# A change to a kernel

A Trainium2 kernel in raw Bass. Each change is traced through the code before it is run; then its result is given, and at the end why.

## The inputs

From the reference program:

~~~python
D_MODEL = 1024
BATCH = 1
SEQ = 256
DEPTH = 1
CONV_CH = 512
CONV_WIDTH = 31
N_HEADS = 8
HEAD_DIM = 64
ATTN_W = N_HEADS * HEAD_DIM
MOBA_BLOCK = 256
MOBA_TOPK = 3
Q_CHUNK = 128
N_EXPERTS = 32
TOP_K = 4
D_FF = D_MODEL
SWIGLU_LIMIT = 7.0
SWIGLU_ALPHA = 1.702
MOE_ROWS = 256
N_IN = 2 * CONV_CH + 3 * ATTN_W + 2 * D_MODEL
EPS = 1e-6
kernel_name = "hybrid_conformer_moba_moe_block"
_drawn_inputs = setup_inputs
def setup_inputs(seed: int = 0) -> dict:
    key = jax.random.key(seed)
    ks = jax.random.split(key, 20)
    L, D, C, A, E, F = DEPTH, D_MODEL, CONV_CH, ATTN_W, N_EXPERTS, D_FF
    n = jax.random.normal
    f32 = jnp.float32
    return {
        "x": n(ks[0], (BATCH, SEQ, D), f32),
        "norm1_g": 1.0 + 0.01 * n(ks[1], (L, D), f32),
        "w_in": n(ks[2], (L, D, N_IN), f32) * D ** -0.5,
        "b_gates": 0.01 * n(ks[3], (L, 2 * D), f32),
        "conv_dw": n(ks[4], (L, CONV_WIDTH, C), f32) * CONV_WIDTH ** -0.5,
        "conv_dw_b": 0.01 * n(ks[5], (L, C), f32),
        "conv_ln_g": 1.0 + 0.01 * n(ks[6], (L, C), f32),
        "conv_ln_b": 0.01 * n(ks[7], (L, C), f32),
        "w_conv_out": n(ks[8], (L, C, D), f32) * C ** -0.5,
        "q_norm_g": 1.0 + 0.01 * n(ks[9], (L, HEAD_DIM), f32),
        "k_norm_g": 1.0 + 0.01 * n(ks[10], (L, HEAD_DIM), f32),
        "w_attn_out": n(ks[11], (L, A, D), f32) * A ** -0.5,
        "w_out": n(ks[12], (L, D, D), f32) * D ** -0.5,
        "norm2_g": 1.0 + 0.01 * n(ks[13], (L, D), f32),
        "w_router": n(ks[14], (L, D, E), f32) * D ** -0.5,
        "b_router": 0.01 * n(ks[15], (L, E), f32),
        "w_up_gate": n(ks[16], (L, E, D, 2 * F), f32) * D ** -0.5,
        "b_up_gate": 0.01 * n(ks[17], (L, E, 2 * F), f32),
        "w_down": n(ks[18], (L, E, F, D), f32) * F ** -0.5,
        "b_down": 0.01 * n(ks[19], (L, E, D), f32),
    }
def setup_inputs(seed=0):
    import zlib
    import numpy as np
    out = dict(_drawn_inputs(seed))
    spreads = {}
    factors = {'norm1_g': 2.987,
     'b_gates': 8.0,
     'conv_dw_b': 8.72,
     'conv_ln_g': 68.217,
     'conv_ln_b': 76.35,
     'q_norm_g': 22.674,
     'k_norm_g': 8.0,
     'b_router': 10.332,
     'b_up_gate': 25.768,
     'b_down': 95.153,
     'norm2_g': 12.052}
    for name, (base, spread) in spreads.items():
        noise = np.random.default_rng([zlib.crc32(name.encode()), seed]).standard_normal(out[name].shape)
        drawn = base * np.exp(spread * noise) if base else spread * noise
        out[name] = __import__('jax').numpy.asarray(drawn.astype(out[name].dtype))
    for name, factor in factors.items():
        out[name] = (out[name] * factor).astype(out[name].dtype)
    return out
~~~

## The kernel

This version passes the check below. Parts that the changes do not touch are left out, as marked.

~~~python
import concourse.bass as bass
from concourse import mybir
from contextlib import ExitStack
F32 = mybir.dt.float32
F32R = mybir.dt.float32r
I32 = mybir.dt.int32
U32 = mybir.dt.uint32
ALU = mybir.AluOpType
ACT = mybir.ActivationFunctionType
AX = mybir.AxisListType
P = 128
T = 256
MT = T // P
D = 1024
KD = D // P
CC = 512
KC = CC // P
TAPS = 31
HEADS = 8
HD = 64
E = 32
TOPK = 4
FF = 1024
LIMIT = 7.0
ALPHA = 1.702
EPS = 1e-6
SLOTS = 64
MAX_TILES = T // SLOTS
ITEMS = TOPK * T // SLOTS + E + 1
T_FIRST, T_EXPERT, T_TILE, T_ORDER = 0, E + 1, E + 1 + ITEMS, E + 1 + 2 * ITEMS
TABLE = T_ORDER + E
WIDE_FIRST, WIDE_EVERY = 3, 4
GROUPS = 9
FAR = 1e30
def hybrid_block(nc, x, norm1_g, w_in, b_gates, conv_dw, conv_dw_b, conv_ln_g, conv_ln_b, w_conv_out,
# ... lines 36 to 38 left out
    with ctx:
        def sb(name, shape, dt=F32):
            return ctx.enter_context(nc.sbuf_tensor(name, shape, dt))
        def sem(name):
            return ctx.enter_context(nc.semaphore(name))
        def sb_placed(name, columns):
            t = sb(name, [P, columns])
            return t, nc.sbuf_base - 4 * columns
        UP_EVEN, EVEN_AT = sb_placed("up_even", KD * 2 * FF)
        UP_ODD, ODD_AT = sb_placed("up_odd", KD * 2 * FF)
        DOWN, DOWN_AT = sb_placed("down", KD * D)
        up = [r[:, :].rearrange("p (k n) -> p k n", k=KD) for r in (UP_EVEN, UP_ODD)]
        down = DOWN[:, :].rearrange("p (k n) -> p k n", k=KD)
        REG_H = sb("reg_h", [P, 2048])
        REG_U = sb("reg_u", [P, 2048])
        REG_E, E_AT = sb_placed("reg_e", 4096)
        REG_R = sb("reg_r", [P, 1152])
        slots = [REG_E[:, :], DOWN[:, 0:4096], DOWN[:, 4096:8192]]
        def part(name, at, column, n):
            return nc.alloc_sbuf_tensor_at(name, [P, n], F32R, offset=at + 4 * column)
        w_lo = [part("w_lo0", E_AT, 0, 4096), part("w_lo1", DOWN_AT, 0, 4096), part("w_lo2", DOWN_AT, 4096, 4096)]
        w_hi = [part("w_hi0", EVEN_AT, 0, 4096), part("w_hi1", EVEN_AT, 4096, 4096)]
        u_r = [part(n, EVEN_AT, 8192 + 2048 * i, 2048)[:, :].rearrange("p (k t) -> p k t", k=KD)
               for i, n in enumerate(("u_hi", "u_lo"))]
        ao_r = [part(n, ODD_AT, 10240 + 1024 * i, 1024)[:, :].rearrange("p (k t) -> p k t", k=KC)
# ... lines 64 to 66 left out
        def tmp(at, n, **kw):
            v = UP_ODD[:, at:at + n]
            return v.rearrange("p (a b) -> p a b", **kw) if kw else v
        gates = tmp(0, 4096, a=16)
        junk = tmp(2048, 1024)
# ... lines 72 to 83 left out
        kT = tmp(14336, 1024, a=KC)
        pT = [tmp(15360 + 384 * i, 384, a=3) for i in range(2)]
        prod = sq[:, 0:2, :]
        hx = REG_H[:, :].rearrange("p (m d) -> p m d", m=MT)
        uT = REG_U[:, :].rearrange("p (k t) -> p k t", k=KD)
        mixT = uT
        u2T = uT
        u2 = REG_E[:, 0:2048].rearrange("p (m d) -> p m d", m=MT)
        bup = REG_E[:, 2048:3072]
        rows = REG_R[0:46, 512:640]
        dwr = REG_R[0:TAPS, 0:512]
        sc = [REG_R[:, 384 * i:384 * i + 384] for i in range(3)]
        junk2 = REG_R[:, 0:1024]
        eq = REG_R[:, 512:768].rearrange("p (m j e) -> p m j e", m=MT, j=TOPK)
        eqg = REG_R[:, 768:1024].rearrange("p (m j e) -> p m j e", m=MT, j=TOPK)
        trow = REG_R[0:1, 640:640 + ITEMS]
        past = REG_R[0:E, 1024:1024 + ITEMS]
        ACT_A, ACT_B, ACT_C, YR = [REG_H[:, 512 * i:512 * i + 512] for i in range(4)]
        actT = REG_U[:, 0:512].rearrange("p (i s) -> p i s", i=4)
        XT = REG_R[:, 0:512].rearrange("p (k s) -> p k s", k=KD)
        hot = REG_R[:, 512:640].rearrange("p (m s) -> p m s", m=MT)
        hotg = REG_R[:, 640:896].rearrange("p (m s) -> p m s", m=MT)
        outs = UP_EVEN[:, 0:2048].rearrange("p (m d) -> p m d", m=MT)
        bdown = sb("bdown", [E, D])
        gT = sb("gates_t", [E, T])
        wr = sb("wr", [P, KD, E])
        ident = sb("ident", [P, P])
        tri = sb("tri", [P, P])
        ones = sb("ones", [P, P])
        iota = sb("iota", [P, T])
        par = sb("par", [P, 46])
        dwT = sb("dwT", [P, KC, TAPS])
# ... lines 116 to 128 left out
        gt4 = sb("gt4", [P, MT, TOPK])
        gate = sb("gate", [P, MT, E])
        msk = sb("msk", [P, MT, E])
        pos = sb("pos", [P, MT, E])
        tcol = sb("tcol", [E, 3])
        wide = sb("wide", [E, 1])
        key = sb("key", [E, 4])
        turn = sb("turn", [E, 1])
        before = sb("before", [E, E])
# ... lines 138 to 142 left out
        pick = sb("pick", [P, E])
        half_of = sb("half_of", [P, P])
        gcur = sb("gcur", [P, MT])
        gslot = sb("gslot", [P, 1])
        bias_r = sb("bias_r", [P, 2, 512], F32R)
        sel = sb("sel", [P, P], F32R)
# ... lines 149 to 153 left out
        bank = [ctx.enter_context(nc.psum_tensor(f"bank{i}", [P, 512], F32)) for i in range(8)]
        HG, HL, GA, YB = bank[0:4]
        S_BANKS, T_BANK, O_BANK = bank[4:6], bank[6], bank[7]
        PAR_BANK, RSTD_BANK = bank[4:6]
# ... lines 158 to 171 left out
        pool_const, qk_scaled, p_scaled = sem("pool_const"), sem("qk_scaled"), sem("p_scaled")
        act_step, dve_step, pool_step = sem("act_step"), sem("dve_step"), sem("pool_step")
# ... lines 174 to 182 left out
        ss2, std2, u2_ready, u2T_ready, v0_ready, expg, tab_ready, gTf, gT_ready, cum_ready = [
            sem(n) for n in ("ss2", "std2", "u2_ready", "u2T_ready", "v0_ready", "expg", "tab_ready", "gTf", "gT_ready", "cum_ready")]
# ... lines 185 to 188 left out
        hot_ready, gathered, xt_ready, hotT_full, scattered, hotT_ready = [
            sem(n) for n in ("hot_ready", "gathered", "xt_ready", "hotT_full", "scattered", "hotT_ready")]
# ... lines 191 to 197 left out
        win = w_in.rearrange("(k p) n -> p k n", p=P)
        stream = [(win[:, :, 512 * i:512 * i + 512], slots[i % 3].rearrange("p (k n) -> p k n", k=KD))
                  for i in range(GROUPS)]
        ATT_W, CONV_W, OUT_W = GROUPS, GROUPS + 1, GROUPS + 2
# ... lines 202 to 206 left out
        for half in range(2):
            stream.append((wout[:, :, 512 * half:512 * half + 512],
                           slots[(OUT_W + half) % 3].rearrange("p (k n) -> p k n", k=KD)))
        def w_parts(i):
            k = stream[i][1].shape[1]
            return [t[:, :].rearrange("p (k n) -> p k n", k=k) for t in (w_hi[i % 2], w_lo[i % 3])]
        def half_cols(w, b):
            n = w.shape[2] // 2
            return w[:, :, b * n:(b + 1) * n]
        def arrived(eng, i):
            eng.wait_ge(slot_in[i % 3], 16 * (i // 3 + (1 if i % 3 else 0)))
        U_XT = 0
        U_G = U_XT + 4
        def group_use(i, b):
            b += 2 * i
            return U_G + b + (b > 15) + (b > 16)
        U_MEAN, U_VAR = U_G + 16, U_G + 18
        U_ATT = U_G + 2 * GROUPS + 2
        U_CONV = U_ATT + 4
        U_OUT = U_CONV + 4
        U_U2T = U_OUT + 4
        U_LOG = U_U2T + 4
        U_TAB = U_LOG + 1
        U_GT = U_TAB + 1
        U_WIDE = U_GT + 1
        U_KEYS = U_WIDE + 1
        U_TURN = U_KEYS + 1
        U_ENDS = U_TURN + 1
        U_ITEMS = U_ENDS + 1
        SCORES = 2
        EXPS = SCORES + 1
        LAST_USE = [group_use(i, 1) for i in range(GROUPS)] + [U_ATT + 3, U_CONV + 3, U_OUT + 1, U_OUT + 3]
        def full(eng, u):
            eng.wait_ge(bank_full[u % 4], u // 4 + 1)
        def freed(eng, u):
            eng.wait_ge(bank_free[u % 4], u // 4 + 1)
        def used(eng, i):
            full(eng, LAST_USE[i])
        @block.sync
        def _(sp):
            for m in range(MT):
                sp.dma_start(hx[:, m, :], x[m * P:(m + 1) * P, :]).then_inc(x_in[m], 16)
            sp.dma_start(dwr, conv_dw).then_inc(par_in, 16)
            sp.dma_start(rows[16:32, :], b_gates.rearrange("(r c) -> r c", c=P)).then_inc(par_in, 16)
            for r, src in ((44, q_norm_g), (45, k_norm_g)):
                sp.dma_start(rows[r:r + 1, :].rearrange("r (h d) -> r h d", h=2),
                             src.rearrange("(r h d) -> r h d", r=1, h=1).to_broadcast([1, 2, HD])).then_inc(par_in, 16)
            def load_up(par_, c, e):
                sp.dma_start(up[par_][:, c, :], w_up_gate[e, c * P:(c + 1) * P, :]).then_inc(up_in[par_][c], 16)
            def load_down(c, e):
                sp.dma_start(down[:, 2 * c:2 * c + 2, :],
                             w_down[e, 2 * c * P:(2 * c + 2) * P, :].rearrange("(r p) n -> p r n", p=P)
                             ).then_inc(down_in[c], 16)
# ... lines 260 to 290 left out
            load_up(1, 4, 1)
            sp.wait_ge(cum_ready, 1)
            with sp.Fori(1, E // 2 - 1) as pair:
                for a in range(2):
# ... lines 295 to 311 left out
            def last_up(t, need):
                for c in range(KD):
                    sp.wait_ge(up_done[c], need)
                    sp.dma_start(up[t % 2][:, c, :],
                                 w_up_gate[bass.ds(expert[t], 1), c * P:(c + 1) * P, :].rearrange("e p n -> p (e n)")
                                 ).then_inc(up_in[t % 2][c], 16)
            def last_down(t, need):
                for c in range(4):
                    sp.wait_ge(down_done[c], need)
                    sp.dma_start(down[:, 2 * c:2 * c + 2, :],
                                 w_down[bass.ds(expert[t], 1), 2 * c * P:(2 * c + 2) * P, :].rearrange(
                                     "e (r p) n -> p (e r) n", p=P)).then_inc(down_in[c], 16)
# ... lines 324 to 334 left out
        def _(pool):
# ... lines 336 to 338 left out
            nc.gpsimd.affine_select(out=ident[:], in_=ones[:], compare_op=ALU.is_equal, fill=0.0,
                                    base=0, pattern=[[-1, P]], channel_multiplier=1).then_inc(pool_const, 1)
            nc.gpsimd.affine_select(out=tri[:], in_=ones[:], compare_op=ALU.is_gt, fill=0.0,
                                    base=0, pattern=[[1, P]], channel_multiplier=-1).then_inc(pool_const, 1)
            nc.gpsimd.iota(iota[:], [[1, T]], base=0, channel_multiplier=0,
                           allow_small_or_imprecise_dtypes=True).then_inc(pool_const, 1)
            nc.gpsimd.iota(dist[:, 0:P], [[-1, P]], base=0, channel_multiplier=1,
                           allow_small_or_imprecise_dtypes=True).then_inc(pool_step, 1)
# ... lines 347 to 349 left out
            nc.gpsimd.affine_select(out=dist[:, 0:P], in_=dist[:, 0:P], compare_op=ALU.is_ge, fill=FAR,
                                    base=0, pattern=[[-1, P]], channel_multiplier=1).then_inc(pool_const, 1)
            nc.gpsimd.affine_select(out=dist[:, P:3 * P], in_=dist[:, P:3 * P], compare_op=ALU.is_ge, fill=FAR,
                                    base=P, pattern=[[-1, T]], channel_multiplier=1).then_inc(pool_const, 1)
            nc.gpsimd.memset(hp, 0.0).then_inc(pool_const, 1)
            nc.gpsimd.iota(exp_col[:, 1:2], [[0, 1]], base=0, channel_multiplier=1,
                           allow_small_or_imprecise_dtypes=True).then_inc(expert_const, 1)
            nc.gpsimd.iota(exp_col[:, 2:3], [[0, 1]], base=0, channel_multiplier=-1,
                           allow_small_or_imprecise_dtypes=True).then_inc(expert_const, 1)
            pool.wait_ge(expert_const, 2)
            nc.gpsimd.tensor_scalar(later[:], exp_col[:, 1:2], 2.0, None, ALU.is_ge).then_inc(expert_const, 1)
            nc.gpsimd.memset(half_of[:], 0.0).then_inc(pool_step, 1)
            pool.wait_ge(pool_step, 5)
            for q in range(4):
                pool.wait_ge(pool_const, 6 + 2 * q)
                nc.gpsimd.tensor_copy(pick[q * E:(q + 1) * E, :], ident[0:E, 0:E]).then_inc(pool_const, 1)
                c = (q % 2) * SLOTS
                pool.wait_ge(pool_const, 7 + 2 * q)
                nc.gpsimd.memset(half_of[q * E:(q + 1) * E, c:c + SLOTS], 1.0).then_inc(pool_const, 1)
            pool.wait_ge(pool_const, 14)
            for i in range(1, len(stream)):
                hi, lo = w_parts(i)
# ... lines 372 to 378 left out
            pool.wait_ge(bias_hi, 1)
            nc.gpsimd.tensor_tensor(bias_r[SLOTS:P], b2[SLOTS:P], bias_r[SLOTS:P].bitcast(F32), ALU.subtract).then_inc(bias_ready, 1)
        @block.scalar
        def _(act):
            steps = [0]
            def step(ins):
                steps[0] += 1
                ins.then_inc(act_step, 1)
                act.wait_ge(act_step, steps[0])
            for r, src, n in ((0, norm1_g, 8), (8, norm2_g, 8), (32, conv_dw_b, 4), (36, conv_ln_g, 4), (40, conv_ln_b, 4)):
                act.dma_start(rows[r:r + n, :], src.rearrange("(r c) -> r c", c=P)).then_inc(par_in, 16)
            act.wait_ge(pool_const, 1)
            step(nc.scalar.activation(st[:, 2:3], epst[:], ACT.Sqrt))
            for m in range(MT):
# ... lines 393 to 401 left out
            def weights_high(i, b):
                arrived(act, i)
                nc.scalar.activation(half_cols(w_parts(i)[0], b), half_cols(stream[i][1], b), ACT.Identity).then_inc(w_hi_ready, 1)
# ... lines 405 to 437 left out
            def gate_bank(b, func):
                u = group_use(5, b)
                full(act, u)
                for c in range(2):
                    k = 2 * b + c
                    ins = nc.scalar.activation(gates[:, k, :], bank[u % 4][:, c * T:(c + 1) * T], func, bias=bgc[:, k:k + 1])
                ins.then_inc(bank_free[u % 4], 1)
# ... lines 445 to 502 left out
            for m in range(MT):
                nc.scalar.activation(u2[:, m, :], hx[:, m, :], ACT.Identity, scale=st[:, 6 + m:7 + m]).then_inc(u2_ready, 1)
            act.wait_ge(v0_ready, 1)
            for m in range(MT):
                ins = nc.scalar.activation(gt4[:, m, :], top[:, m, 0:TOPK], ACT.Exp, bias=st[:, 16 + m:17 + m],
                                           accum_out=st[:, 18 + m:19 + m])
            ins.then_inc(expg, 1)
            act.wait_ge(cum_ready, 1)
            items = act.value_load(cum[0:1, E:E + 1], min_val=1, max_val=ITEMS - 1)
            with act.Fori(0, items) as n:
# ... lines 513 to 528 left out
        def _(dve):
            steps = [0]
            def done(ins):
                steps[0] += 1
                ins.then_inc(dve_step, 1)
                return steps[0]
            def step(ins):
                dve.wait_ge(dve_step, done(ins))
            nc.vector.memset(ys[:].bitcast(F32), 0.0).then_inc(y_ready, 1)
            nc.vector.memset(hotT[:].bitcast(F32), 0.0).then_inc(hotT_ready, 1)
# ... lines 539 to 556 left out
            nc.vector.tensor_tensor(u_r[1], uT, u_r[0].bitcast(F32), ALU.subtract).then_inc(u_lo_ready, 1)
            dve.wait_ge(pool_const, 6)
            for b in range(2):
                for u in (U_G + b, U_G + 2 + b):
# ... lines 561 to 588 left out
            for j in range(4):
                i, m = divmod(j, 2)
                dve.wait_ge(qkT_full, j + 1)
                nc.vector.tensor_scalar((qT, kT)[i][:, :, m * P:(m + 1) * P], bank[4 + j][:].rearrange("p (a b) -> p a b", a=4),
                                        (qg, kg)[i], None, ALU.mult).then_inc(qkT_ready, 1)
            def attention_low(c):
                dve.wait_ge(o_hi, c + 1)
                nc.vector.tensor_tensor(ao_r[1][:, c, :], O_BANK[:, 0:T], ao_r[0][:, c, :].bitcast(F32), ALU.subtract).then_inc(o_read, 1)
            for h in range(HEADS + 1):
                if h < HEADS:
# ... lines 599 to 603 left out
                    nc.vector.scalar_tensor_tensor(s, dist, -slope * HD ** 0.5, S_BANKS[h % 2][:, 0:384],
                                                   ALU.mult, ALU.add).then_inc(s_read, 1)
                    dve.wait_ge(s_read, h + 1)
                    done(nc.vector.reduce_max(mx[:, h % 2, 0:1], s[:, 0:P], AX.X))
                    step(nc.vector.reduce_max(mx[:, h % 2, 1:2], s[:, P:3 * P], AX.X))
                    nc.vector.tensor_scalar(nmx[:, h % 2, :], mx[:, h % 2, :], -HD ** -0.5, None, ALU.mult).then_inc(nmx_ready, 1)
                if h >= 1:
                    g = h - 1
# ... lines 612 to 614 left out
                    s = sc[g % 3]
                    nc.vector.tensor_scalar(s[:, 0:P], s[:, 0:P], rsm[:, g % 2, 0:1], None, ALU.mult).then_inc(p_scaled, 1)
                    nc.vector.tensor_scalar(s[:, P:3 * P], s[:, P:3 * P], rsm[:, g % 2, 1:2], None, ALU.mult).then_inc(p_scaled, 1)
                if h < HEADS:
                    taps(*[early_taps + (TAPS - early_taps) * (h + i) // HEADS for i in range(2)])
# ... lines 620 to 623 left out
            nc.vector.scalar_tensor_tensor(xc, bank[U_MEAN % 4][:, 0:T].unsqueeze(1).to_broadcast([P, KC, T]), -1.0 / CC, cv,
                                           ALU.mult, ALU.add).then_inc(bank_free[U_MEAN % 4], 1)
            freed(dve, U_MEAN)
            nc.vector.tensor_tensor(sq, xc, xc, ALU.mult).then_inc(sqr_ready, 1)
# ... lines 628 to 646 left out
            def mix_low(b):
                dve.wait_ge(mix_hi, b + 1)
                m = slice(2 * b, 2 * b + 2)
                nc.vector.tensor_tensor(u_r[1][:, m, :], mixT[:, m, :], u_r[0][:, m, :].bitcast(F32), ALU.subtract).then_inc(mix_lo, 1)
            for b in range(4):
# ... lines 652 to 655 left out
                nc.vector.tensor_tensor(prod, bank[u % 4][:].rearrange("p (a b) -> p a b", a=2),
                                        gates[:, 2 * b:2 * b + 2, :], ALU.mult).then_inc(bank_free[u % 4], 1)
                freed(dve, u)
                freed(dve, U_ATT + b)
                nc.vector.tensor_tensor(mixT[:, 2 * b:2 * b + 2, :], mixT[:, 2 * b:2 * b + 2, :], prod, ALU.add).then_inc(mix_ready, 1)
                if b >= 1:
                    mix_low(b - 1)
            mix_low(3)
            def add_to_h(n, m):
                u = U_OUT + 2 * n + m
                full(dve, u)
                hs = hx[:, m, n * 512:(n + 1) * 512]
                nc.vector.tensor_tensor(hs, hs, bank[u % 4][:], ALU.add).then_inc(bank_free[u % 4], 1)
            for m in range(MT):
                add_to_h(0, m)
            for m in range(MT):
                add_to_h(1, m)
                for b in range(2):
                    u = U_U2T + 2 * m + b
                    full(dve, u)
                    nc.vector.tensor_tensor(u2T[:, 4 * b:4 * b + 4, m * P:(m + 1) * P],
                                            bank[u % 4][:].rearrange("p (a b) -> p a b", a=4),
                                            g2c[:, 4 * b:4 * b + 4].unsqueeze(2).to_broadcast([P, 4, P]),
                                            ALU.mult).then_inc(bank_free[u % 4], 1)
            dve.wait_ge(std2, 1)
            nc.vector.reciprocal(st[:, 6:8], st[:, 14:16]).then_inc(rstd2, 1)
            dve.wait_ge(rstd2, 1)
            full(dve, U_LOG)
            dve.wait_ge(small_in, 48)
            for m in range(MT):
                ins = nc.vector.scalar_tensor_tensor(lg[:, m, :], bank[U_LOG % 4][:, m * E:(m + 1) * E], st[:, 6 + m:7 + m],
                                                     brt[:], ALU.mult, ALU.add)
            ins.then_inc(bank_free[U_LOG % 4], 1)
            freed(dve, U_LOG)
            for m in range(MT):
                last = done(nc.vector.max(top[:, m, :], lg[:, m, :]))
            dve.wait_ge(dve_step, last)
            nc.vector.tensor_scalar(st[:, 16:18], top[:, :, 0], -1.0, None, ALU.mult).then_inc(v0_ready, 1)
            for m in range(MT):
                last = done(nc.vector.max_index(topi[:, m, :], top[:, m, :], lg[:, m, :]))
            dve.wait_ge(dve_step, last)
            step(nc.vector.tensor_copy(topf[:], topi[:]))
            full_shape = [P, MT, TOPK, E]
            step(nc.vector.tensor_tensor(eq, iota[:, 0:E].unsqueeze(1).unsqueeze(1).to_broadcast(full_shape),
                                         topf[:, :, 0:TOPK].unsqueeze(3).to_broadcast(full_shape), ALU.is_equal))
            nc.vector.tensor_reduce(msk[:], eq.rearrange("p m j e -> p m e j"), AX.X, ALU.add).then_inc(tab_ready, 1)
            dve.wait_ge(expg, 1)
            step(nc.vector.reciprocal(st[:, 18:20], st[:, 18:20]))
            step(nc.vector.tensor_tensor(gt4[:], gt4[:], st[:, 18:20].unsqueeze(2).to_broadcast([P, MT, TOPK]), ALU.mult))
            step(nc.vector.tensor_tensor(eqg, eq, gt4[:].unsqueeze(3).to_broadcast(full_shape), ALU.mult))
            nc.vector.tensor_reduce(gate[:], eqg.rearrange("p m j e -> p m e j"), AX.X, ALU.add).then_inc(gTf, 1)
            full(dve, U_TAB)
            tb = bank[U_TAB % 4]
            cn = tb[0:E, 2 * E:2 * E + 1]
            step(nc.vector.tensor_scalar(tcol[:, 0:1], cn, float(SLOTS), 1.0, ALU.is_gt, ALU.add))
            dve.wait_ge(expert_const, 3)
            nc.vector.tensor_scalar(wide[:], cn, float(SLOTS), later[:], ALU.is_gt, ALU.mult).then_inc(wide_ready, 1)
            step(nc.vector.scalar_tensor_tensor(tcol[:, 1:2], cn, 2.0 * SLOTS, tcol[:, 0:1], ALU.is_gt, ALU.add))
            step(nc.vector.scalar_tensor_tensor(exp_col[:, 0:1], cn, 3.0 * SLOTS, tcol[:, 1:2], ALU.is_gt, ALU.add))
            dve.wait_ge(tab_ready, 1)
            nc.vector.scalar_tensor_tensor(pos[:], tb[:, 0:2 * E].rearrange("p (m e) -> p m e", m=MT), 1.0, msk[:],
                                           ALU.add, ALU.mult).then_inc(bank_free[U_TAB % 4], 1)
            full(dve, U_WIDE)
            w = bank[U_WIDE % 4][0:E, 0:1]
            step(nc.vector.scalar_tensor_tensor(key[:, 0:1], exp_col[:, 1:2], -2.0, w, ALU.add, ALU.subtract))
            step(nc.vector.tensor_scalar(key[:, 1:2], w, float(WIDE_EVERY), WIDE_FIRST + 0.5, ALU.mult, ALU.add))
            step(nc.vector.tensor_scalar(key[:, 2:3], key[:, 1:2], key[:, 0:1], wide[:], ALU.subtract, ALU.mult))
            nc.vector.tensor_tensor(key[:, 3:4], key[:, 2:3], key[:, 0:1], ALU.add).then_inc(bank_free[U_WIDE % 4], 1)
            full(dve, U_GT)
            nc.vector.tensor_copy(gT[:], bank[U_GT % 4][0:E, 0:T]).then_inc(bank_free[U_GT % 4], 1)
            freed(dve, U_WIDE)
            full(dve, U_KEYS)
            step(nc.vector.tensor_scalar(before[:], bank[U_KEYS % 4][0:E, 0:E], key[:, 3:4], None, ALU.is_lt))
            step(nc.vector.tensor_reduce(turn[:], before[:], AX.X, ALU.add))
            nc.vector.tensor_scalar(at_turn[:], iota[0:E, 0:E + 1], turn[:], None, ALU.is_equal).then_inc(bank_free[U_KEYS % 4], 1)
            full(dve, U_TURN)
            nc.vector.tensor_copy(by_turn[:], bank[U_TURN % 4][0:E, 0:2]).then_inc(bank_free[U_TURN % 4], 1)
            full(dve, U_ENDS)
            nc.vector.tensor_scalar(past, iota[0:E, 0:ITEMS], bank[U_ENDS % 4][0:E, 0:1], None, ALU.is_ge).then_inc(bank_free[U_ENDS % 4], 1)
            freed(dve, U_TAB)
            done(nc.vector.tensor_scalar(pos[:], pos[:], -1.0, None, ALU.add))
            full(dve, U_ITEMS)
            ib = bank[U_ITEMS % 4]
            done(nc.vector.tensor_copy(cum[0:1, T_FIRST:T_FIRST + E + 1], ib[0:1, 0:E + 1]))
            done(nc.vector.tensor_copy(cum[0:1, T_EXPERT:T_EXPERT + ITEMS], ib[0:1, 64:64 + ITEMS]))
            done(nc.vector.tensor_copy(cum[0:1, T_ORDER:T_ORDER + E], ib[0:1, 192:192 + E]))
            step(nc.vector.tensor_tensor(trow, iota[0:1, 0:ITEMS], ib[0:1, 128:128 + ITEMS], ALU.subtract))
            nc.vector.tensor_scalar(cum[0:1, T_TILE:T_TILE + ITEMS], trow, MAX_TILES - 1.0, None, ALU.min).then_inc(cum_ready, 1)
            dve.wait_ge(cum_ready, 1)
            dve.wait_ge(pool_const, 14)
            def build(n):
                e = dve.value_load(cum[0:1, bass.ds(n + T_EXPERT, 1)], min_val=0, max_val=E - 1)
                j = dve.value_load(cum[0:1, bass.ds(n + T_TILE, 1)], min_val=0, max_val=MAX_TILES - 1)
                slot = iota[:, bass.ds(j * SLOTS, SLOTS)]
                for m in range(MT):
                    nc.vector.tensor_scalar(hot[:, m, :], slot, pos[:, m, bass.ds(e, 1)], None, ALU.is_equal).then_inc(hot_ready, 1)
                for m in range(MT):
                    place = pos[:, m, bass.ds(e, 1)]
                    nc.vector.tensor_scalar(hotg[:, m, :].rearrange("p (r s) -> p r s", r=2),
                                            slot.unsqueeze(1).to_broadcast([P, 2, SLOTS]),
                                            place, None, ALU.is_equal).then_inc(hot_ready, 1)
                    nc.vector.tensor_scalar(gcur[:, m:m + 1], gate[:, m, bass.ds(e, 1)], 1.0, None, ALU.mult).then_inc(hot_ready, 1)
                nc.vector.tensor_scalar(sel[:], half_of[:], pick[:, bass.ds(e, 1)], None, ALU.mult).then_inc(hot_ready, 1)
            def gathered_to_xt(n):
                dve.wait_ge(gathered, n + 1)
                nc.vector.tensor_tensor(XT, GA[:].rearrange("p (k s) -> p k s", k=KD),
                                        g2c.unsqueeze(2).to_broadcast([P, KD, SLOTS]), ALU.mult).then_inc(xt_ready, 1)
            build(0)
            dve.wait_ge(seeded, 1)
            nc.vector.memset(ACT_C[:, 0:1], 0.0).then_inc(h_free, 1)
            gathered_to_xt(0)
            items = dve.value_load(cum[0:1, E:E + 1], min_val=1, max_val=ITEMS - 1)
            with dve.Fori(0, items) as n:
                dve.wait_ge(scattered, n + 1)
                nc.vector.tensor_copy(hotT[:], GA[:, 0:T].rearrange("p (m t) -> p m t", m=MT)).then_inc(moe_step, 1)
                nc.vector.tensor_copy(gslot[:], GA[:, T:T + 1]).then_inc(hotT_ready, 1)
                build(n + 1)
                dve.wait_ge(up_done[KD - 1], n + 1)
                nc.vector.tensor_scalar(ACT_A, HG[:], LIMIT, None, ALU.min).then_inc(clip_ready, 1)
                nc.vector.tensor_scalar(ACT_C, HL[:], LIMIT, -LIMIT, ALU.min, ALU.max).then_inc(h_free, 1)
                dve.wait_ge(clip_ready, n + 1)
                dve.wait_ge(h_free, n + 2)
                nc.vector.scalar_tensor_tensor(ACT_C, ACT_C, 1.0, ACT_A, ALU.add, ALU.mult).then_inc(moe_step, 1)
                dve.wait_ge(moe_step, 2 * n + 2)
                dve.wait_ge(sigm_ready, n + 1)
# ... lines 781 to 784 left out
                for half in range(2):
                    r = slice(half * SLOTS, (half + 1) * SLOTS)
                    ins = nc.vector.tensor_tensor(ys[SLOTS:P, half, :], YR[r, :], ys[0:SLOTS, half, :].bitcast(F32), ALU.subtract)
                ins.then_inc(y_ready, 1)
            dve.wait_ge(scattered, items + 1)
# ... lines 790 to 792 left out
        def _(pe):
            mm = nc.tensor.matmul
            def claim(u):
                if u >= 4:
                    freed(pe, u - 4)
            def product(o, lhs, rhs, n):
                for k in range(n):
                    ins = mm(o, lhs(k), rhs(k), start=(k == 0), stop=(k == n - 1))
                return ins
            pe.wait_ge(pool_const, 1)
            for m in range(MT):
                pe.wait_ge(x_in[m], 16)
# ... lines 805 to 818 left out
            ins.then_inc(rstd_row, 1)
            def product3(o, lhs, rhs, n, before=None):
                for k in range(n):
                    if before:
                        before(k)
                    for i, (a, b) in enumerate(((0, 0), (0, 1), (1, 0))):
                        ins = mm(o, lhs(a, k), rhs(b, k), start=(k == 0 and i == 0), stop=(k == n - 1 and i == 2))
                return ins
            def split(i, b):
                pe.wait_ge(w_lo_ready, 2 * (i - 1) + b + 1)
            def channel_group_bank(i, b, after=None):
                split(i, b)
                w = w_parts(i)
# ... lines 832 to 854 left out
            for b in range(2):
                channel_group_bank(1, b)
            def token_group(i, base, before=None):
                w = w_parts(i)
                for b in range(2):
                    split(i, b)
                    for m in range(MT):
                        u = base + m
                        if b == 0:
                            claim(u)
                        ins = product3(bank[u % 4][:, b * T:(b + 1) * T], lambda a, k: u_r[a][:, k, m * P:(m + 1) * P],
                                       lambda a, k: w[a][:, k, b * T:(b + 1) * T], KD, before if b == 0 and m == 0 else None)
                        if b == 1:
                            ins.then_inc(bank_full[u % 4], 1)
            for i in range(2, 5):
                token_group(i, U_G + 2 * i)
            def head(h):
                q0 = (h % 2) * HD
                return slice(q0, q0 + HD), h // 2
            def scores(h):
                r, c = head(h)
                if h < 2:
                    pe.wait_ge(qkT_ready, 4)
                else:
                    pe.wait_ge(s_read, h - 1)
                s = S_BANKS[h % 2]
                mm(s[:, 0:P], qT[r, c, 0:P], kT[r, c, 0:P], start=True, stop=True)
                mm(s[:, P:3 * P], qT[r, c, P:T], kT[r, c, :], start=True, stop=True).then_inc(s_full, 1)
            def transposed_probs(h):
                pe.wait_ge(p_scaled, 2 * h + 2)
                if h >= 1:
                    pe.wait_ge(t_read, h)
                for j in range(3):
                    ins = nc.tensor.transpose(T_BANK[:, j * P:(j + 1) * P], sc[h % 3][:, j * P:(j + 1) * P], ident[:])
                ins.then_inc(t_full, 1)
            def attend(h):
                r, c = head(h)
                pe.wait_ge(t_read, h + 1)
                if h % 2 == 0 and h >= 2:
                    pe.wait_ge(o_read, h // 2)
                p = pT[h % 2]
                v = [vv[:, m, h * HD:(h + 1) * HD] for m in range(MT)]
                mm(O_BANK[r, 0:P], v[0], p[:, 0, :], start=True, stop=True)
                mm(O_BANK[r, P:T], v[0], p[:, 1, :], start=True, stop=False)
                mm(O_BANK[r, P:T], v[1], p[:, 2, :], start=False, stop=True).then_inc(pv_done, 1)
            def qk_transposes():
                pe.wait_ge(qk_scaled, 2)
                for j in range(4):
                    i, m = divmod(j, 2)
                    for c in range(KC):
                        ins = nc.tensor.transpose(bank[4 + j][:, c * P:(c + 1) * P], (qn, kn)[i][:, m, c * P:(c + 1) * P], ident[:])
                    ins.then_inc(qkT_full, 1)
# ... lines 907 to 931 left out
            def branch(i, base, src, b):
                if b % 2 == 0:
                    split(i, b // 2)
                w = w_parts(i)
                u = base + b
                claim(u)
                for c in range(2):
                    ch = 2 * b + c
                    ins = product3(bank[u % 4][:, c * T:(c + 1) * T], lambda a, k: w[a][:, k, ch * P:(ch + 1) * P],
                                   lambda a, k: src[a][:, k, :], KC)
                ins.then_inc(bank_full[u % 4], 1)
# ... lines 943 to 949 left out
            def transpose_h(m):
                freed(pe, U_OUT + m)
                freed(pe, U_OUT + 2 + m)
                for b in range(2):
                    u = U_U2T + 2 * m + b
                    claim(u)
                    for j in range(4):
                        k = 4 * b + j
                        ins = nc.tensor.transpose(bank[u % 4][:, j * P:(j + 1) * P], hx[:, m, k * P:(k + 1) * P], ident[:])
                    ins.then_inc(bank_full[u % 4], 1)
            def logits(m):
                for b in range(2):
                    freed(pe, U_U2T + 2 * m + b)
                return product(bank[U_LOG % 4][:, m * E:(m + 1) * E], lambda k: u2T[:, k, m * P:(m + 1) * P], lambda k: wr[:, k, :], KD)
            w = w_parts(OUT_W + 1)
            for b in range(2):
                split(OUT_W + 1, b)
            for m in range(MT):
                u = U_OUT + 2 + m
                claim(u)
                for b in range(2):
                    ins = product3(bank[u % 4][:, b * T:(b + 1) * T], lambda a, k: u_r[a][:, k, m * P:(m + 1) * P],
                                   lambda a, k: w[a][:, k, b * T:(b + 1) * T], KD)
                    if b == 1:
                        ins.then_inc(bank_full[u % 4], 1)
                    elif m == 1:
                        transpose_h(0)
            pe.wait_ge(small_in, 48)
            claim(U_LOG)
            logits(0)
            transpose_h(1)
            def seed(j):
                return mm(acc[j][:], ident[:], hx[:, j // 2, j % 2 * 512:(j % 2 + 1) * 512], start=True, stop=False, skip_group_check=True)
            seed(0)
            logits(1).then_inc(bank_full[U_LOG % 4], 1)
            seed(1)
            seed(2)
            pe.wait_ge(tab_ready, 1)
            claim(U_TAB)
            tb = bank[U_TAB % 4]
            mm(tb[:, 0:E], tri[:], msk[:, 0, :], start=True, stop=True)
            mm(tb[:, E:2 * E], ones[:], msk[:, 0, :], start=True, stop=False)
            mm(tb[:, E:2 * E], tri[:], msk[:, 1, :], start=False, stop=True)
            mm(tb[0:E, 2 * E:2 * E + 1], msk[:, 0, :], ones[:, 0:1], start=True, stop=False)
            mm(tb[0:E, 2 * E:2 * E + 1], msk[:, 1, :], ones[:, 0:1], start=False, stop=True).then_inc(bank_full[U_TAB % 4], 1)
            pe.wait_ge(wide_ready, 1)
            claim(U_WIDE)
            mm(bank[U_WIDE % 4][0:E, 0:1], tri[0:E, 0:E], wide[:], start=True, stop=True).then_inc(bank_full[U_WIDE % 4], 1)
            pe.wait_ge(gTf, 1)
            claim(U_GT)
            for m in range(MT):
                ins = mm(bank[U_GT % 4][0:E, m * P:(m + 1) * P], gate[:, m, :], ident[:], start=True, stop=True)
            ins.then_inc(bank_full[U_GT % 4], 1)
            freed(pe, U_WIDE)
            claim(U_KEYS)
            mm(bank[U_KEYS % 4][0:E, 0:E], key[:, 3:4].to_broadcast([E, E]), ident[0:E, 0:E], start=True, stop=True).then_inc(bank_full[U_KEYS % 4], 1)
            freed(pe, U_KEYS)
            claim(U_TURN)
            o = bank[U_TURN % 4]
            mm(o[0:E, 0:1], at_turn[:, 0:E], exp_col[:, 0:1], start=True, stop=True)
            mm(o[0:E, 1:2], at_turn[:, 0:E], exp_col[:, 2:3], start=True, stop=False)
            mm(o[0:E, 1:2], at_turn[:, 1:E + 1], exp_col[:, 1:2], start=False, stop=True).then_inc(bank_full[U_TURN % 4], 1)
            freed(pe, U_TURN)
            claim(U_ENDS)
            tiles, jump = by_turn[:, 0:1], by_turn[:, 1:2]
            mm(bank[U_ENDS % 4][0:E, 0:1], tri[0:E, 0:E], tiles, start=True, stop=False)
            mm(bank[U_ENDS % 4][0:E, 0:1], ident[0:E, 0:E], tiles, start=False, stop=True).then_inc(bank_full[U_ENDS % 4], 1)
            claim(U_ITEMS)
            ib = bank[U_ITEMS % 4]
            mm(ib[0:1, 0:E + 1], tiles, tri[0:E, 0:E + 1], start=True, stop=True)
            mm(ib[0:1, 192:192 + E], exp_col[:, 1:2], at_turn[:, 0:E], start=True, stop=True)
            freed(pe, U_ENDS)
            mm(ib[0:1, 64:64 + ITEMS], jump, past, start=True, stop=True)
            mm(ib[0:1, 128:128 + ITEMS], tiles, past, start=True, stop=True).then_inc(bank_full[U_ITEMS % 4], 1)
            def scatter():
                for m in range(MT):
                    for half in range(2):
                        ins = mm(acc[2 * m + half][:], hotT[:, m, :], ys[:, half, :], start=False, stop=False, skip_group_check=True)
                ins.then_inc(scattered, 1)
            def gather(n):
                pe.wait_ge(hot_ready, 7 * n + MT)
                for k in range(KD):
                    for m in range(MT):
                        ins = mm(GA[:, k * SLOTS:(k + 1) * SLOTS], u2[:, m, k * P:(k + 1) * P], hot[:, m, :],
                                 start=(m == 0), stop=(m == MT - 1))
                ins.then_inc(gathered, 1)
            seed(3).then_inc(seeded, 1)
            pe.wait_ge(u2_ready, MT)
            gather(0)
            pe.wait_ge(bias_ready, 1)
            pe.wait_ge(cum_ready, 1)
            places = [(b_[half * SLOTS:(half + 1) * SLOTS, :], (2 * g + half) * 512)
                      for g, b_ in enumerate((HG, HL)) for half in range(2)]
            with pe.Fori(0, E // 2) as pair:
                for a in range(2):
                    e = pe.snap(2 * pair + a)
                    first = pe.value_load(cum[0:1, bass.ds(e, 1)], min_val=0, max_val=ITEMS - 1)
                    end = pe.value_load(cum[0:1, bass.ds(e + 1, 1)], min_val=1, max_val=ITEMS - 1)
                    with pe.Fori(first, end) as n:
                        pe.wait_ge(xt_ready, n + 1)
                        for m in range(MT):
                            nc.tensor.transpose(GA[:, m * P:(m + 1) * P], hotg[:, m, :], ident[:])
                        mm(GA[:, T:T + 1], hotg[:, 0, :], gcur[:, 0:1], start=True, stop=False)
                        mm(GA[:, T:T + 1], hotg[:, 1, :], gcur[:, 1:2], start=False, stop=True)
                        pe.wait_ge(h_free, n + 1)
                        for g, b_ in enumerate((HG, HL)):
                            mm(b_[:], sel[:], bias_r[:, g, :], start=True, stop=False, skip_group_check=True)
                        for k in range(KD):
                            pe.wait_ge(up_in[a][k], 16 * pair + 16)
                            for o, f in places:
                                ins = mm(o, XT[:, k, :], up[a][:, k, f:f + 512], start=False, stop=(k == KD - 1), skip_group_check=True)
                            ins.then_inc(up_done[k], 1)
                            if k == 1:
                                pe.wait_ge(y_ready, n + 1)
                                pe.wait_ge(hotT_ready, n + 1)
                                scatter()
                        gather(n + 1)
                        pe.wait_ge(act_ready, n + 1)
                        for i in range(4):
# ... lines 1069 to 1086 left out
_INS = ["x", "norm1_g", "w_in", "b_gates", "conv_dw", "conv_dw_b", "conv_ln_g", "conv_ln_b", "w_conv_out",
        "q_norm_g", "k_norm_g", "w_attn_out", "w_out", "norm2_g", "w_router", "b_router",
        "w_up_gate", "b_up_gate", "w_down", "b_down"]
def kernel(**inputs):
# ... lines 1091 to 1095 left out
    for name in _INS:
# ... lines 1097 to 1099 left out
        args.append(nc.dram_tensor("in_" + name, a.shape, mybir.dt.from_np(a.dtype), kind="ExternalInput").ap())
    result = nc.dram_tensor("out_0", (T, D), F32, kind="ExternalOutput").ap()
# ... lines 1102 to 1105 left out
~~~

## The check

Each version is built for the chip and then run in the instruction-level simulator with its race detector on. The run must end, and the outputs must be finite and agree with the reference within bounds. A version can fail by a data race, a semaphore race, a deadlock, NaN or inf, wrong values, a read of memory that it has not written, or a refusal by the build. The simulator fills memory that was never written with NaN and refuses most reads of bytes that still belong to an earlier tile.

## Change 1, to the kernel above

~~~diff
--- before.py
+++ after.py
@@ -96,7 +96,7 @@
         junk2 = REG_R[:, 0:1024]
         eq = REG_R[:, 512:768].rearrange("p (m j e) -> p m j e", m=MT, j=TOPK)
         eqg = REG_R[:, 768:1024].rearrange("p (m j e) -> p m j e", m=MT, j=TOPK)
-        trow = REG_R[0:1, 640:640 + ITEMS]
+        trow = REG_R[0:1, 1088:1088 + ITEMS]
         past = REG_R[0:E, 1024:1024 + ITEMS]
         ACT_A, ACT_B, ACT_C, YR = [REG_H[:, 512 * i:512 * i + 512] for i in range(4)]
         actT = REG_U[:, 0:512].rearrange("p (i s) -> p i s", i=4)
@@ -227,12 +227,12 @@
         U_U2T = U_OUT + 4
         U_LOG = U_U2T + 4
         U_TAB = U_LOG + 1
-        U_GT = U_TAB + 1
-        U_WIDE = U_GT + 1
-        U_KEYS = U_WIDE + 1
-        U_TURN = U_KEYS + 1
-        U_ENDS = U_TURN + 1
-        U_ITEMS = U_ENDS + 1
+        U_WIDE = U_TAB + 2
+        U_GT = U_TAB + 3
+        U_KEYS = U_TAB + 4
+        U_TURN = U_TAB + 6
+        U_ENDS = U_TAB + 7
+        U_ITEMS = U_TAB + 8
         SCORES = 2
         EXPS = SCORES + 1
         LAST_USE = [group_use(i, 1) for i in range(GROUPS)] + [U_ATT + 3, U_CONV + 3, U_OUT + 1, U_OUT + 3]
@@ -680,6 +680,16 @@
             dve.wait_ge(std2, 1)
             nc.vector.reciprocal(st[:, 6:8], st[:, 14:16]).then_inc(rstd2, 1)
             dve.wait_ge(rstd2, 1)
+            def build_hot(slot, e):
+                for m in range(MT):
+                    nc.vector.tensor_scalar(hot[:, m, :], slot, pos[:, m, e], None, ALU.is_equal).then_inc(hot_ready, 1)
+            def build_rest(slot, e):
+                for m in range(MT):
+                    nc.vector.tensor_scalar(hotg[:, m, :].rearrange("p (r s) -> p r s", r=2),
+                                            slot.unsqueeze(1).to_broadcast([P, 2, SLOTS]),
+                                            pos[:, m, e], None, ALU.is_equal).then_inc(hot_ready, 1)
+                    nc.vector.tensor_scalar(gcur[:, m:m + 1], gate[:, m, e], 1.0, None, ALU.mult).then_inc(hot_ready, 1)
+                nc.vector.tensor_scalar(sel[:], half_of[:], pick[:, e], None, ALU.mult).then_inc(hot_ready, 1)
             full(dve, U_LOG)
             dve.wait_ge(small_in, 48)
             for m in range(MT):
@@ -715,6 +725,8 @@
             dve.wait_ge(tab_ready, 1)
             nc.vector.scalar_tensor_tensor(pos[:], tb[:, 0:2 * E].rearrange("p (m e) -> p m e", m=MT), 1.0, msk[:],
                                            ALU.add, ALU.mult).then_inc(bank_free[U_TAB % 4], 1)
+            freed(dve, U_TAB)
+            step(nc.vector.tensor_scalar(pos[:], pos[:], -1.0, None, ALU.add))
             full(dve, U_WIDE)
             w = bank[U_WIDE % 4][0:E, 0:1]
             step(nc.vector.scalar_tensor_tensor(key[:, 0:1], exp_col[:, 1:2], -2.0, w, ALU.add, ALU.subtract))
@@ -723,6 +735,7 @@
             nc.vector.tensor_tensor(key[:, 3:4], key[:, 2:3], key[:, 0:1], ALU.add).then_inc(bank_free[U_WIDE % 4], 1)
             full(dve, U_GT)
             nc.vector.tensor_copy(gT[:], bank[U_GT % 4][0:E, 0:T]).then_inc(bank_free[U_GT % 4], 1)
+            build_hot(iota[:, 0:SLOTS], slice(0, 1))
             freed(dve, U_WIDE)
             full(dve, U_KEYS)
             step(nc.vector.tensor_scalar(before[:], bank[U_KEYS % 4][0:E, 0:E], key[:, 3:4], None, ALU.is_lt))
@@ -732,8 +745,8 @@
             nc.vector.tensor_copy(by_turn[:], bank[U_TURN % 4][0:E, 0:2]).then_inc(bank_free[U_TURN % 4], 1)
             full(dve, U_ENDS)
             nc.vector.tensor_scalar(past, iota[0:E, 0:ITEMS], bank[U_ENDS % 4][0:E, 0:1], None, ALU.is_ge).then_inc(bank_free[U_ENDS % 4], 1)
-            freed(dve, U_TAB)
-            done(nc.vector.tensor_scalar(pos[:], pos[:], -1.0, None, ALU.add))
+            dve.wait_ge(pool_const, 14)
+            build_rest(iota[:, 0:SLOTS], slice(0, 1))
             full(dve, U_ITEMS)
             ib = bank[U_ITEMS % 4]
             done(nc.vector.tensor_copy(cum[0:1, T_FIRST:T_FIRST + E + 1], ib[0:1, 0:E + 1]))
@@ -741,26 +754,17 @@
             done(nc.vector.tensor_copy(cum[0:1, T_ORDER:T_ORDER + E], ib[0:1, 192:192 + E]))
             step(nc.vector.tensor_tensor(trow, iota[0:1, 0:ITEMS], ib[0:1, 128:128 + ITEMS], ALU.subtract))
             nc.vector.tensor_scalar(cum[0:1, T_TILE:T_TILE + ITEMS], trow, MAX_TILES - 1.0, None, ALU.min).then_inc(cum_ready, 1)
-            dve.wait_ge(cum_ready, 1)
-            dve.wait_ge(pool_const, 14)
             def build(n):
                 e = dve.value_load(cum[0:1, bass.ds(n + T_EXPERT, 1)], min_val=0, max_val=E - 1)
                 j = dve.value_load(cum[0:1, bass.ds(n + T_TILE, 1)], min_val=0, max_val=MAX_TILES - 1)
                 slot = iota[:, bass.ds(j * SLOTS, SLOTS)]
-                for m in range(MT):
-                    nc.vector.tensor_scalar(hot[:, m, :], slot, pos[:, m, bass.ds(e, 1)], None, ALU.is_equal).then_inc(hot_ready, 1)
-                for m in range(MT):
-                    place = pos[:, m, bass.ds(e, 1)]
-                    nc.vector.tensor_scalar(hotg[:, m, :].rearrange("p (r s) -> p r s", r=2),
-                                            slot.unsqueeze(1).to_broadcast([P, 2, SLOTS]),
-                                            place, None, ALU.is_equal).then_inc(hot_ready, 1)
-                    nc.vector.tensor_scalar(gcur[:, m:m + 1], gate[:, m, bass.ds(e, 1)], 1.0, None, ALU.mult).then_inc(hot_ready, 1)
-                nc.vector.tensor_scalar(sel[:], half_of[:], pick[:, bass.ds(e, 1)], None, ALU.mult).then_inc(hot_ready, 1)
+                build_hot(slot, bass.ds(e, 1))
+                build_rest(slot, bass.ds(e, 1))
             def gathered_to_xt(n):
                 dve.wait_ge(gathered, n + 1)
                 nc.vector.tensor_tensor(XT, GA[:].rearrange("p (k s) -> p k s", k=KD),
                                         g2c.unsqueeze(2).to_broadcast([P, KD, SLOTS]), ALU.mult).then_inc(xt_ready, 1)
-            build(0)
+            dve.wait_ge(cum_ready, 1)
             dve.wait_ge(seeded, 1)
             nc.vector.memset(ACT_C[:, 0:1], 0.0).then_inc(h_free, 1)
             gathered_to_xt(0)
@@ -984,6 +988,16 @@
             logits(1).then_inc(bank_full[U_LOG % 4], 1)
             seed(1)
             seed(2)
+            def gather_part(k):
+                for m in range(MT):
+                    ins = mm(GA[:, k * SLOTS:(k + 1) * SLOTS], u2[:, m, k * P:(k + 1) * P], hot[:, m, :],
+                             start=(m == 0), stop=(m == MT - 1))
+                return ins
+            def gather(n):
+                pe.wait_ge(hot_ready, 7 * n + MT)
+                for k in range(KD):
+                    ins = gather_part(k)
+                ins.then_inc(gathered, 1)
             pe.wait_ge(tab_ready, 1)
             claim(U_TAB)
             tb = bank[U_TAB % 4]
@@ -1003,12 +1017,17 @@
             freed(pe, U_WIDE)
             claim(U_KEYS)
             mm(bank[U_KEYS % 4][0:E, 0:E], key[:, 3:4].to_broadcast([E, E]), ident[0:E, 0:E], start=True, stop=True).then_inc(bank_full[U_KEYS % 4], 1)
+            pe.wait_ge(hot_ready, MT)
+            pe.wait_ge(u2_ready, MT)
+            for k in range(3):
+                gather_part(k)
             freed(pe, U_KEYS)
             claim(U_TURN)
             o = bank[U_TURN % 4]
             mm(o[0:E, 0:1], at_turn[:, 0:E], exp_col[:, 0:1], start=True, stop=True)
             mm(o[0:E, 1:2], at_turn[:, 0:E], exp_col[:, 2:3], start=True, stop=False)
             mm(o[0:E, 1:2], at_turn[:, 1:E + 1], exp_col[:, 1:2], start=False, stop=True).then_inc(bank_full[U_TURN % 4], 1)
+            gather_part(3)
             freed(pe, U_TURN)
             claim(U_ENDS)
             tiles, jump = by_turn[:, 0:1], by_turn[:, 1:2]
@@ -1018,6 +1037,7 @@
             ib = bank[U_ITEMS % 4]
             mm(ib[0:1, 0:E + 1], tiles, tri[0:E, 0:E + 1], start=True, stop=True)
             mm(ib[0:1, 192:192 + E], exp_col[:, 1:2], at_turn[:, 0:E], start=True, stop=True)
+            gather_part(4)
             freed(pe, U_ENDS)
             mm(ib[0:1, 64:64 + ITEMS], jump, past, start=True, stop=True)
             mm(ib[0:1, 128:128 + ITEMS], tiles, past, start=True, stop=True).then_inc(bank_full[U_ITEMS % 4], 1)
@@ -1026,16 +1046,10 @@
                     for half in range(2):
                         ins = mm(acc[2 * m + half][:], hotT[:, m, :], ys[:, half, :], start=False, stop=False, skip_group_check=True)
                 ins.then_inc(scattered, 1)
-            def gather(n):
-                pe.wait_ge(hot_ready, 7 * n + MT)
-                for k in range(KD):
-                    for m in range(MT):
-                        ins = mm(GA[:, k * SLOTS:(k + 1) * SLOTS], u2[:, m, k * P:(k + 1) * P], hot[:, m, :],
-                                 start=(m == 0), stop=(m == MT - 1))
-                ins.then_inc(gathered, 1)
+            for k in range(5, KD):
+                ins = gather_part(k)
+            ins.then_inc(gathered, 1)
             seed(3).then_inc(seeded, 1)
-            pe.wait_ge(u2_ready, MT)
-            gather(0)
             pe.wait_ge(bias_ready, 1)
             pe.wait_ge(cum_ready, 1)
             places = [(b_[half * SLOTS:(half + 1) * SLOTS, :], (2 * g + half) * 512)
~~~

### Trace

1. The hunks, in order.
 - `trow`: REG_R columns 640.. become 1088.., on partition 0.
 - Unit numbers: WIDE, GT, KEYS, TURN, ENDS and ITEMS are renumbered, which moves their PSUM banks and their bank_full and bank_free counts.
 - DVE gains `build_hot` and `build_rest` (hot, hotg, gcur, sel, hot_ready).
 - The `pos - 1` step moves up behind `freed(dve, U_TAB)`.
 - `build_hot(iota[:, 0:SLOTS], slice(0, 1))` is placed after the gT copy.
 - `build_rest`, with the pool_const 14 wait, is placed after `past`; the old `pos - 1` leaves that place.
 - `build(0)` is removed, and the cum_ready wait moves below the definitions.
 - PE gains `gather_part`; `gather` moves up.
 - PE runs parts 0-2 after KEYS, 3 after TURN, 4 inside ITEMS and 5-7 after ITEMS. The u2_ready wait moves up and `gather(0)` goes.

2. Unit numbers. U_G = 4, U_ATT = 4+18+2 = 24, U_CONV = 28, U_OUT = 32, U_U2T = 36, U_LOG = 40, U_TAB = 41.
 - Before: GT 42, WIDE 43, KEYS 44, TURN 45, ENDS 46, ITEMS 47.
 - After: WIDE 43 (bank 3), GT 44 (bank 0), KEYS 45 (bank 1), TURN 47 (bank 3), ENDS 48 (bank 0), ITEMS 49 (bank 1).
 - Units 42 and 46 are skipped, and both belong to bank 2, which is GA.

3. Do the skipped units break the counts? `full` waits for `u // 4 + 1`.
 - Bank 0: LOG 11, GT 12, ENDS 13.
 - Bank 1: TAB 11, KEYS 12, ITEMS 13.
 - Bank 3: the second U2T pair ends at unit 39 with 10, then WIDE 11, TURN 12.
 - Bank 2 stops at unit 38 with 10, and no printed line waits for more there.
 Each unit has one bank_full increment on PE, issued in that per-bank order, so every threshold is met by its own increment.

4. Claims: `claim(u)` waits for `freed(u - 4)`. WIDE waits for 39, GT for LOG, KEYS for TAB, TURN for WIDE, ENDS for GT, ITEMS for KEYS. Each of these has a DVE increment: TAB on the `pos` instruction, GT on the gT copy, KEYS on `at_turn`, and so on. Could KEYS overwrite bank 1 while DVE still reads TAB? The `cn` readers for tcol and exp_col are followed by a `step` wait, `wide` is covered by PE's wide_ready wait, and `pos` carries the free. Bank 1 is quiet when KEYS starts.

5. Later owners of these banks. HG is bank 0, HL bank 1, YB bank 3. PE enters the expert loop after `pe.wait_ge(cum_ready, 1)`. The three `done` copies and the trow `step` are all waited for by DVE before the cum_ready instruction, so the ITEMS reads of bank 1 are over. ENDS (bank 0) is covered by `freed(pe, U_ENDS)` and TURN (bank 3) by `freed(pe, U_TURN)`. Nothing is left pending on them.

6. GA early. Is bank 2 free when part 0 is written? Its last reader is the DVE u2T multiply of unit 38. `logits(1)` has `freed(pe, U_U2T + 2 * m + b)` for units 38 and 39, and precedes the gathers on PE. During parts 0-7 DVE reads banks 0, 1 and 3 only, so no two engines meet in bank 2.

7. Accumulation in GA. Each part is two matmuls, m=0 with start and m=1 with stop, back to back in columns 64k to 64k+63. The Trainium skill's PSUM page says a first matmul clears bits over the whole bank but leaves data, so finished parts survive the next part's start. No group in GA is open across another start. The unit matmuls between parts write other banks.

8. Does `hot` hold the right values at part 0? PE runs `pe.wait_ge(hot_ready, MT)`, value 2. `build_hot` supplies exactly 2, then `build_rest` 2+2+1 = 5, in all 7. For trip n, `gather(n + 1)` waits for 7(n+1)+2: 9, 16, 23 and so on, and `build` gives two hot increments first. The counts match on the first, a middle and the last trip.

9. Does item 0 always mean expert 0, tile 0? `past` is `iota >= end`, and every expert has at least 1 tile because tcol starts from `is_gt` plus 1. At n=0, `past` is all zero, so the jump sum gives expert 0 and trow gives tile 0. The order agrees: expert 0 has key -2, expert 1 has -1, and the rest are 0 or above, since `later` keeps experts 0 and 1 from being wide and e-2-w counts only wide experts in 2..e-1. Fixed `iota[:, 0:SLOTS]` and `slice(0, 1)` therefore equal what the removed `build(0)` loaded, and `slice(0, 1)` leaves [P, 1] pointer scalars as before.

10. pos. `freed(dve, U_TAB)` waits for the `pos` product (bank_free[1] at 11), and then `step` waits for the subtraction. `build_hot` thus reads a finished pos. The step counter stays consistent because `done` counts every call.

11. gate and pick. The gate reduce increments gTf; PE waits for gTf before GT, and DVE has passed `full(dve, U_GT)` before `build_rest`. pick and half_of are covered by `dve.wait_ge(pool_const, 14)`, now just above `build_rest`; the Pool raises that during its constants, before the weight loop, so it needs nothing from DVE here.

12. REG_R overlaps. hot is 512:640, over eq. eq's readers are the msk reduce (DVE waited for tab_ready) and the eqg multiply (`step`). hotg is 640:896, over eq and eqg; the eqg reader is the gate reduce, finished by step 11. ITEMS = 16+32+1 = 49, so past is 1024:1073 and trow 1088:1137, inside 1152 and off past. Left at 640, trow would have hit hotg, now built before it. The last printed owner of 1088.. is `sc[2]`, whose attention consumers finish long before; past already reuses its neighbours. junk2 ends at 1024.

13. u2. ACT writes u2 with u2_ready 2; PE waits for `u2_ready` before part 0. Could ACT be stuck behind PE there? Lines 445 to 502 are partly left out, but ACT issues u2 before expg, DVE needs expg for gate, and PE has already passed gTf. The u2 instructions were therefore issued before PE reaches this wait.

14. Cycle check between PE and DVE. PE after KEYS waits for hot_ready 2; DVE gets there after `full(U_WIDE)` and `full(U_GT)`, both issued by PE earlier. DVE then waits for KEYS, already issued. PE part 3 comes after TURN is issued, and part 4 precedes `freed(pe, U_ENDS)`, which needs only ENDS. DVE's seeded wait follows cum_ready, and PE reaches `seed(3)` without needing anything DVE does later. The chain moves forward.

15. Removed lines. `gather(0)` took u2_ready and hot_ready with it; both reappear before part 0. `gathered` goes up once, on part 7, and `gathered_to_xt(0)` waits for 1. The DVE cum_ready wait still precedes the `items` load and every `build`. The memset of ACT_C overwrites hx after `seeded`; the u2 reads of hx now finish before `seed(3)`, as PE has waited for u2_ready.

16. Weighing. No fault was reached. The riskiest new access is the early gather into GA while the routing table is still being made; skipping units 42 and 46 plus `freed(pe, U_U2T + 2 * m + b)` close it, and the fixed expert 0 is closed by zero `past` at n=0. Unseen lines using REG_R above 1073 remain a small doubt. The forecast is a pass.

Verdict before the run: it passes the check (chance of passing: 92 in 100).

### Result

The version passed the check.

## Why change 1 passed

A near version failed with a data race:

~~~text
RaceCondition: Single-core race (core 0)
WRITE(reg_r) without proper synchronization with prior op WRITE(reg_r) which is DVE instruction #276, but this WRITE is only synchronized with DVE instructions through #275.
Prior Instruction I-1516 : DVE TensorScalarPtr wait:S[pool_const]>=14 out=[dt.float32@reg_r_set+640:[[1152, 128], [1, 128]]] in=[dt.float32@iota_set:[[256, 128], [0, 2], [1, 64]], dt.float32@pos_set:[[64, 128], [1, 1]]] op0=AluOpType.is_equal reverse0=False op1=AluOpType.bypass reverse1=False apply_transpose=False is_tensor_scalar_addr=False is_scalar_tensor_tensor=False is_tensor_tensor_scan=False negate_second_output=False  update:S[hot_ready]++1
[cut]
~~~

From that version to this one:

~~~diff
--- before.py
+++ after.py
@@ -97,5 +97,5 @@
         eq = REG_R[:, 512:768].rearrange("p (m j e) -> p m j e", m=MT, j=TOPK)
         eqg = REG_R[:, 768:1024].rearrange("p (m j e) -> p m j e", m=MT, j=TOPK)
-        trow = REG_R[0:1, 640:640 + ITEMS]
+        trow = REG_R[0:1, 1088:1088 + ITEMS]
         past = REG_R[0:E, 1024:1024 + ITEMS]
         ACT_A, ACT_B, ACT_C, YR = [REG_H[:, 512 * i:512 * i + 512] for i in range(4)]
@@ -1020,5 +1020,4 @@
             pe.wait_ge(hot_ready, MT)
             pe.wait_ge(u2_ready, MT)
-            freed(pe, U_U2T + 1)
             for k in range(3):
                 gather_part(k)
~~~

The change runs `build_rest(iota[:, 0:SLOTS], slice(0, 1))` before the routing table is finished, so `hotg` (REG_R columns 640 to 895) is written before DVE writes `trow`. With `trow = REG_R[0:1, 640:640 + ITEMS]` the two share partition 0, columns 640 to 688.

The near version's message names that pair's first half: DVE instruction #276 writes `reg_r_set+640` over 128 columns, the first `hotg` half, and a later write to reg_r is ordered only after #275. The later writer is not printed, but the repair moves only `trow` within REG_R and passes, so it is the `trow` subtraction. `hotg` increments `hot_ready`, which DVE does not wait on there, and the rule in the message is that program order on DVE does not order two writes to the same bytes. The Trainium skill's Vector engine page likewise denies that the pipeline flush makes a same-engine read-after-write safe.

In this version `trow` is columns 1088 to 1136, past `hotg` (ends 895), clear of `past` (1024 to 1072) and inside 1152. In the kernel before the change, `build(0)` came after `dve.wait_ge(cum_ready, 1)`, and cum_ready rises on the instruction that reads `trow`, so column 640 was safe there.

The near version also had `freed(pe, U_U2T + 1)`; its removal loses nothing, since `logits(0)` already waits for that unit.

On a chip. No chip run of this version is shown, and a pass in the simulator leaves that open.

The trace in hindsight. The forecast was right, and step 12 decided it: "Left at 640, trow would have hit hotg, now built before it", with 49 items and the ranges recounted correctly. Step 6 leaned on `logits(1)` for units 38 and 39, which holds. Two small statements are false. Step 1 counts WIDE among the units that "are renumbered, which moves their PSUM banks", but `U_WIDE` is 43, in bank 3, before and after the change, as step 2's own lists show. Step 13 calls lines 445 to 502 "partly left out", while the listing leaves out all of them. Step 3's counts hold for the units in use: 42 and 46 now have no bank_full increment, and no printed later unit of bank 2 needs one. Steps 12 and 13 rested partly on left-out lines: the other users of `sc[2]`, and ACT's lines before u2. The pass settles the doubt about REG_R above 1073 for the simulator.

To carry over. When a block of writes is moved ahead of a wait on the same engine, list the scratch views that alias its destination and are written or read between the new and old places, and give them a separate address where the data of either are still to be read: a wait orders the pair but does not keep the data.
